# A change to a kernel

A Trainium2 kernel in Tile. Each change is traced through the code before it is run; then its result is given, and at the end why.

## The inputs

From the reference program:

~~~python
D_MODEL = 1024
BATCH = 1
SEQ = 256
DEPTH = 1
CHUNK = 64
CONV_A_GROUPS = 8
CONV_A_GROUP_DIM = D_MODEL // 16
CONV_A_DIM = CONV_A_GROUPS * CONV_A_GROUP_DIM
CONV_A_WIDTH = 3
DN_HEADS = 4
DN_HEAD_DIM = D_MODEL // 8
DN_DIM = DN_HEADS * DN_HEAD_DIM
DN_CONV_WIDTH = 4
MIX_DIM = CONV_A_DIM + DN_DIM
IN_PROJ_DIM = 3 * CONV_A_DIM + 4 * DN_DIM + 2 * DN_HEADS
N_GROUPS = 4
EXPERTS_PER_GROUP = 8
N_EXPERTS = N_GROUPS * EXPERTS_PER_GROUP
TOP_K = 2
EXPERT_FF = D_MODEL // 2
MOE_BLOCK = 128
EPS = 1e-6
DEPTH_2 = 2
N_EVEN = (DEPTH_2 + 1) // 2
N_ODD = DEPTH_2 // 2
RET_HEADS = 4
RET_DV = D_MODEL // 2 // RET_HEADS
RET_DK = RET_DV
ROPE_BASE = 10000.0
GLA_HEADS = 4
GLA_DV = D_MODEL // 2 // GLA_HEADS
GLA_DK = GLA_DV // 2
GLA_RANK = 16
GLA_TAU = 16.0
AB_IN = sum(AB_SIZES)
HGRN_DK = 128
HGRN_HEADS = D_MODEL // HGRN_DK
HGRN_DV = D_MODEL // HGRN_HEADS
C_IN = 4 * D_MODEL
D_FF = ((8 * D_MODEL // 3 + 255) // 256) * 256
N_EXPERTS_2 = 8
_drawn_inputs = setup_inputs
def setup_inputs(seed=0):
    out = dict(first_inputs(seed))
    for name, value in second_inputs(seed + 1).items():
        if name != "x":
            out[name + "_2"] = value
    return out
def setup_inputs(seed=0):
    import zlib
    import numpy as np
    out = dict(_drawn_inputs(seed))
    spreads = {}
    factors = {'norm_mix_g_2': 2.91,
     'norm_ffn_g_2': 9.13,
     'final_norm_g_2': 8.076,
     'gla_b_a2_2': 4.074,
     'ret_norm_g_2': 22.853,
     'gla_norm_g_2': 8.0,
     'hgrn_lb_logits_2': 8.0,
     'hgrn_norm_g_2': 30.417}
    for name, (base, spread) in spreads.items():
        noise = np.random.default_rng([zlib.crc32(name.encode()), seed]).standard_normal(out[name].shape)
        drawn = base * np.exp(spread * noise) if base else spread * noise
        out[name] = __import__('jax').numpy.asarray(drawn.astype(out[name].dtype))
    for name, factor in factors.items():
        out[name] = (out[name] * factor).astype(out[name].dtype)
    return out
~~~

## The kernel

This version passes the check below. Parts that the changes do not touch are left out, as marked.

~~~python
import math
from contextlib import ExitStack
import numpy as np
import concourse.bass as bass
import concourse.tile as tile
from concourse import mybir
from concourse.bass import ds
from concourse._compat import with_exitstack
F32 = mybir.dt.float32
F32R = mybir.dt.float32r
I32 = mybir.dt.int32
AF = mybir.ActivationFunctionType
# ... lines 13 to 16 left out
KD = 8
EPS = 1e-6
def _constants():
# ... lines 20 to 24 left out
    ca.append(np.broadcast_to(np.arange(1, 129, dtype=f), (128, 128)))
# ... lines 26 to 29 left out
    ca.append(sel)
    c_a = np.concatenate(ca, axis=1)
    cp1 = [upper, np.ones((128, 128), f), upper]
    for lev in range(7):
        s = 1 << lev
        same = (row // (2 * s)) == (col // (2 * s))
        cp1.append((same & ((row // s) % 2 == 0) & ((col // s) % 2 == 1)).astype(f))
    c_p1 = np.concatenate(cp1, axis=1)
    mm = []
    for lev in range(6, -1, -1):
        s = 1 << lev
        same = (row // s) == (col // s)
        odd = (col // s) % 2 == 1
        mm.append((same & np.where(odd, row <= col, row > col)).astype(f))
# ... lines 44 to 48 left out
    for lev in range(5, -1, -1):
        s = 1 << lev
        same = (j64 // (2 * s)) == (c64 // (2 * s))
        cp2.append((same & ((j64 // s) % 2 == 0) & ((c64 // s) % 2 == 1)).astype(f))
    cp2.append((j64 == c64).astype(f))
    lg = np.log1p(-np.exp2(-5.0 - np.arange(4)))
    for h in range(4):
        for jb, ib, w in ((0, 0, 256), (1, 1, 128)):
# ... lines 57 to 59 left out
            cp2.append(d.astype(f))
    cp2.append((((row + 64) % 128) == col).astype(f))
    inv = (np.float32(10000.0) ** (-np.arange(0, 128, 2, dtype=f) / f(128))).astype(f)
    sgn = np.where(p < 64, -1.0, 1.0).astype(f)
    cp2.append(np.stack([inv[p % 64], sgn], axis=1))
# ... lines 65 to 86 left out
def _layout(inputs):
    a = {k: np.asarray(v) for k, v in inputs.items()}
    def by_part(w):
        return np.ascontiguousarray(w.reshape(KD, 128, w.shape[1]).transpose(1, 0, 2).reshape(128, -1))
    cols = np.concatenate([a[n].reshape(-1, 128) for n, _ in _COLN], axis=0)
# ... lines 92 to 94 left out
    g["wba1"] = by_part(a["w_in"][0][:, 3584:3592])
    g["wba2"] = by_part(a["ab_w_in_2"][0][:, 3584:3600])
    g["rw1"] = by_part(np.concatenate([a["router_group_w"][0], a["router_expert_w"][0]], axis=1))
    g["rw2"] = by_part(a["moe_router_2"][0])
    g["wa2"] = np.concatenate([a["gla_w_a2_2"][0], a["gla_w_a2_2"][0], a["gla_b_a2_2"]], axis=0)
    g.update(_CONST)
    return g
@with_exitstack
def kernel_body(ctx: ExitStack, tc: tile.TileContext, I, out: bass.AP, dbg=None, stop=None):
    nc = tc.nc
# ... lines 105 to 111 stand in the diff
    PB = ctx.enter_context(tc.tile_pool(name="psb", bufs=2, space=bass.MemoryType.PSUM))
    PC = ctx.enter_context(tc.tile_pool(name="psc", bufs=4, space=bass.MemoryType.PSUM))
    def banks(**kinds):
        for kind, pools in kinds.items():
            PSP[kind] = [pools, 0]
    def bank(kind="ps", rot=None):
        e = rot or PSP[kind]
        pool = e[0][e[1] % len(e[0])]
        e[1] += 1
        return pool.tile([128, 512], F32, name=kind, tag="bank")
# ... lines 122 to 125 left out
    def bcast_rows(src, n):
        return bass.AP(tensor=src.tensor, offset=src.offset, ap=[[0, 128], [1, n]])
# ... lines 128 to 143 left out
    COLS = base.tile([128, I["cols"].shape[1]], F32, name="COLS")
# ... lines 145 to 150 left out
    small = ctx.enter_context(tc.tile_pool(name="small", bufs=2))
    b8 = ctx.enter_context(tc.tile_pool(name="b8", bufs=4))
    gbp = ctx.enter_context(tc.tile_pool(name="gbp", bufs=1))
    rtp = ctx.enter_context(tc.tile_pool(name="rtp", bufs=1))
    def big(dt=F32, name="b8"):
        return b8.tile([128, 2048], dt, name=name, tag="b8")
    def load_gain(src):
        gb = gbp.tile([128, D], F32, name="gb", tag="gb")
        nc.gpsimd.dma_start(gb, bcast_rows(src, D))
# ... lines 160 to 165 left out
    def warm(func, src):
        w = small.tile([128, 1], F32, name="warm")
        return S.activation(w, src, func)
    def square_sums(src, junk, ss, t, n):
        return S.activation(junk, src, AF.Square, accum_out=ss[:, t, n:n + 1])
# ... lines 171 to 179 left out
    def keep_busy(ps, src, n):
        for _ in range(n):
            tc.keep_in_program_order(PE.matmul(ps[:, 0:128], src, src, start=True, stop=True, skip_group_check=True))
    class Norm:
        def __init__(self, gain, pools, prior=None):
            self.gb = load_gain(gain)
            self.rot = [pools, 0]
            self.prior = None
            if prior is not None:
                both = big()
# ... lines 190 to 192 left out
        def begin(self, at_once=False):
            self.at_once = at_once
            self.busy = (ident, 0 if self.prior is None else 12)
# ... lines 196 to 199 left out
            self.H = big().rearrange("p (t d) -> p t d", t=2)
            self.xh = big(F32R, "xh").rearrange("p (k t) -> p k t", k=KD)
            self.xl = big(F32R, "xl").rearrange("p (k t) -> p k t", k=KD)
# ... lines 203 to 206 left out
            if self.prior is not None:
                self.ss1 = small.tile([128, 2, 2], F32, name="ss1")
                self.rs1 = small.tile([128, 2], F32, name="rs1")
        def stage(self, t, n):
            ns = slice(n * 512, n * 512 + 512)
# ... lines 212 to 214 left out
            if self.prior is None:
                square_sums(X[:, t, ns], junk, ss, t, n)
            else:
                z = self.Z[:, t * 512:t * 512 + 512]
                ss1, rs1 = self.ss1, self.rs1[:, c]
                square_sums(X[:, t, ns], junk, ss1, t, n)
                V.tensor_tensor(z, X[:, t, ns], self.prior[:, ns], op=ALU.mult)
                square_sums(z, junk, ss, t, n)
            if n == 0:
                if self.prior is None:
# ... lines 225 to 229 left out
                h = (V if self.at_once else G).tensor_tensor(H[:, t, ns], X[:, t, ns], self.gb[:, ns], op=ALU.mult)
# ... lines 231 to 233 left out
            if self.prior is not None:
                V.scalar_tensor_tensor(rs, ss1[:, t, 1:2], EPS / D, rs, op0=ALU.mult, op1=ALU.add)
            self.rooted = rms_cols(self.rs, ss, t)
            h = (V if t or self.prior is None else G).tensor_tensor(H[:, t, ns], X[:, t, ns], self.gb[:, ns],
# ... lines 238 to 249 left out
        def turn(self, t, dg, behind):
            for q in range(2):
# ... lines 252 to 254 left out
                for c in range(4):
                    k = 4 * q + c
                    PE.matmul(ps[:, c * 128:c * 128 + 128], self.H[:, t, k * 128:(k + 1) * 128], dg, start=(c == 0),
                              stop=True, skip_group_check=True)
                o = (slice(None), slice(4 * q, 4 * q + 4), slice(t * 128, t * 128 + 128))
                self.done = split(self.xh[o], self.xl[o], ps.rearrange("p (c t) -> p c t", c=4), behind=behind)[0]
# ... lines 261 to 267 left out
    class Route:
        def __init__(self, src, n, gcol, gain, pools, eighth):
            self.n, self.rot, self.eighth = n, [pools, 0], eighth
            self.rw = rtp.tile([128, KD, 36], F32, name="rw")[:, :, :n]
            tc.keep_in_program_order(nc.gpsimd.dma_start(self.rw, src.rearrange("p (k c) -> p k c", k=KD)))
            self.gb = load_gain(gain)
            G.tensor_tensor(self.rw, self.rw, gcol[:, :, None].to_broadcast([128, KD, n]), op=ALU.mult)
        def begin(self):
            self.H = big().rearrange("p (t d) -> p t d", t=2)
            self.HT = big().rearrange("p (k t) -> p k t", k=KD)
# ... lines 278 to 282 left out
        def stage(self, t, h):
            H, HT, rs, n = self.H, self.HT, self.rs, self.n
            ns = slice(h * 512, h * 512 + 512)
            square_sums(X[:, t, ns], self.junk, self.ss, t, h)
            o, x, g = H[:, t, ns], X[:, t, ns], self.gb[:, ns]
# ... lines 288 to 298 left out
                return
            self.rooted = None
            rms_cols(rs, self.ss, t)
            ps = bank("nt", self.rot)
            for k in range(KD):
                PE.matmul(ps[:, 0:n], HT[:, k, t * 128:t * 128 + 128], self.rw[:, k, :], start=(k == 0),
                          stop=(k == KD - 1))
            V.tensor_scalar(self.LG[:, t], ps[:, 0:n], rs[:, t:t + 1], None, op0=ALU.mult)
    def split(hi, lo, src, eng=None, behind=None):
        c = S.copy(hi, src)
# ... lines 309 to 315 stand in the diff
            assert shape == tuple(src.shape)
            return views
        return start_raw(src)
    def load_ahead(*srcs, after=None):
# ... lines 320 to 342 stand in the diff
        parts = []
        eng = G if ring["first"] else V
        ring["first"] = False
        for v in views:
            for i in range(0, v.shape[1], h):
                n = min(h, v.shape[1] - i)
                hi, lo = [wsp.tile([128, 1024], F32R, name=t, tag=t)[:, :n * b].rearrange("p (a b) -> p a b", a=n)
                          for t in ("whi", "wlo")]
                _, lo_i = split(hi, lo, v[:, i:i + n, :], eng if after is not None or len(parts) < 3 else V, ring["behind"] if eng is G and len(parts) >= ring["free"] else None)
                if eng is G and after is not None and len(parts) >= 2:
                    queue_behind(lo_i, after)
                parts.append((hi, lo))
# ... lines 355 to 358 left out
    def pick(parts, k):
        h = parts[0][0].shape[1]
# ... lines 361 to 364 left out
    def proj_fm(w, c0, n, xh, xl, sink, parts=None):
        parts = parts or split_w(load_raw(cols_of(w, c0, n)))
        nf = (n + 127) // 128
        pss = [bank("pj") for _ in range((nf + 1) // 2)]
        h = parts[0][0].shape[1]
        for k0 in range(0, KD, h):
            for f in range(nf):
                m = min(128, n - f * 128)
                o = pss[f // 2][:m, (f % 2) * 256:(f % 2) * 256 + 256]
                for k in range(k0, k0 + h):
                    hi, lo = pick(parts, k)
                    hi, lo = hi[:, f * 128:f * 128 + m], lo[:, f * 128:f * 128 + m]
                    PE.matmul(o, hi, xh[:, k, :], start=(k == 0 and f % 2 == 0), stop=False, skip_group_check=True)
                    PE.matmul(o, hi, xl[:, k, :], start=False, stop=False, skip_group_check=True)
                    PE.matmul(o, lo, xh[:, k, :], start=False, stop=(k == 7), skip_group_check=True)
        sink(pss)
    def proj_tm(w, c0, n, xh, xl, sink):
        parts = split_w(load_raw(cols_of(w, c0, n)))
        pss = [bank("pj") for _ in range(2)]
        h = parts[0][0].shape[1]
# ... lines 385 to 394 left out
    def out_acc(acc, w, r0, nk, yh, yl, k0, first, last, nxt=None):
        raw = load_raw(w[r0:r0 + 128 * nk, :].rearrange("(k p) c -> p k c", p=128))
        parts = split_w(raw)
        def part(k, t, n):
            hi, lo = pick(parts, k)
            ts = slice(t * 128, t * 128 + 128)
            ns = slice(n * 512, n * 512 + 512)
            o = acc[t][n]
            PE.matmul(o, yh[:, k0 + k, ts], hi[:, ns], start=(first and k == 0), stop=False)
            PE.matmul(o, yl[:, k0 + k, ts], hi[:, ns], start=False, stop=False)
            PE.matmul(o, yh[:, k0 + k, ts], lo[:, ns], start=False, stop=(last and k == nk - 1))
        if not last:
            for k in range(nk):
                for t in range(2):
                    for n in range(2):
                        part(k, t, n)
            return
        if nxt is not None:
            nxt.begin()
        for t in range(2):
            for n in range(2):
                for k in range(nk):
                    part(k, t, n)
                add_acc(acc, t, n, nxt)
    def add_acc(acc, t, n, nxt):
        xs_ = X[:, t, n * 512:(n + 1) * 512]
        V.tensor_tensor(xs_, xs_, acc[t][n], op=ALU.add)
        if nxt is not None:
            nxt.stage(t, n)
    def tok_sums(tiles, n, sel):
        ps = bank()
        for f, sq in enumerate(tiles):
            PE.matmul(ps[0:n, 0:256], sel(f, n), sq, start=(f == 0), stop=(f == len(tiles) - 1))
# ... lines 428 to 433 left out
    def bcast_tok(o, s, c):
        for t in range(2):
            PE.matmul(o[:, t * 128:t * 128 + 128], s[:, t, c:c + 1].to_broadcast([128, 128]), ident, start=True,
                      stop=True, skip_group_check=True)
    def mixer1(norm, nxt):
        es = ExitStack()
        banks(ps=[PA, PB], pj=[PC], acc=[PC])
        wk = es.enter_context(tc.tile_pool(name="p1", bufs=1))
        wk2 = es.enter_context(tc.tile_pool(name="p1b", bufs=2))
        env["sm"] = es.enter_context(tc.tile_pool(name="p1s", bufs=2))
# ... lines 444 to 450 left out
        load_ahead(cols_of(w_in, 1536, 512))
# ... lines 452 to 463 left out
        ps = bank()
        for k in range(KD):
            for x_ in (xh, xl):
                PE.matmul(ps[0:16, 0:256], wb[:, k].rearrange("p h c -> p (h c)"), x_[:, k, :],
                          start=(k == 0 and x_ is xh), stop=(k == KD - 1 and x_ is xl))
        baT = wk.tile([16, 256], F32, name="baT1")
        V.tensor_copy(baT, ps[0:16, 0:256])
        ps = bank()
# ... lines 472 to 491 left out
        for h in range(4):
# ... lines 493 to 496 left out
            PE.matmul(ps[:, 0:256], gm[:, 0], UU, start=True, stop=False, skip_group_check=True)
            PE.matmul(ps[:, 128:256], gt[:, 1, h:h + 1].to_broadcast([128, 128]), U, start=False, stop=False,
                      skip_group_check=True)
            PE.matmul(ps[:, 256:384], gm[:, 1], U, start=False, stop=True, skip_group_check=True)
# ... lines 501 to 530 left out
        sv = tok_sums(qs + squares(k), 8, sel_head)
# ... lines 532 to 534 left out
        V.tensor_scalar(rq2, sv[:, :, 0:4], EPS, 128.0, op0=ALU.add, op1=ALU.mult)
        V.reciprocal(rq2, rq2)
        V.tensor_scalar(nk, sv[:, :, 4:8], EPS, None, op0=ALU.add)
# ... lines 538 to 540 left out
        for h in range(4):
            pa, pk = bank(), bank()
            for dst, rhs in ((pk, k), (pa, q)):
                PE.matmul(dst[:, 0:256], k[:, h, 0:128], rhs[:, h, :], start=True, stop=True, skip_group_check=True)
                PE.matmul(dst[:, 256:384], k[:, h, 128:256], rhs[:, h, 128:256], start=True, stop=True,
                          skip_group_check=True)
# ... lines 547 to 556 left out
        def level(lev, b):
# ... lines 558 to 573 left out
            for h in range(4):
                PE.matmul(cols(ps[:, h * 128:(h + 1) * 128], 0), C[:, h], cols(Tm[:, b, h], 0), start=True, stop=True,
                          skip_group_check=True)
            S.copy(cols(flat(CTs), 0), cols(ps, 0))
            pp = bank()
            for h in range(4):
                PE.matmul(cols(pp[:, h * 128:(h + 1) * 128], 1), CTs[:, h], cols(Tt[:, b, h], 1), start=True, stop=True,
                          skip_group_check=True)
# ... lines 582 to 599 left out
        def delta():
# ... lines 601 to 603 left out
            for h in range(4):
                PE.matmul(ps[:, h * 128:(h + 1) * 128], Tt[:, 0, h], VT[:, 0, h], start=True, stop=True,
                          skip_group_check=True)
# ... lines 607 to 609 left out
            for h in range(4):
                PE.matmul(ps[:, h * 128:(h + 1) * 128], NT[:, h, 128:256], W0[:, h], start=True, stop=True,
                          skip_group_check=True)
            V.tensor_tensor(VT[:, 1], VT[:, 1], hv(ps), op=ALU.subtract)
            ps = bank()
            for h in range(4):
                PE.matmul(ps[:, h * 128:(h + 1) * 128], Tt[:, 1, h], VT[:, 1, h], start=True, stop=True,
                          skip_group_check=True)
# ... lines 618 to 621 left out
            for i in range(2):
                po = bank()
                for f in range(2):
                    h = 2 * i + f
                    PE.matmul(po[:, f * 256:f * 256 + 256], U0[:, h], AT[:, h, 0:256], start=(f == 0), stop=False,
                              skip_group_check=True)
                    PE.matmul(po[:, f * 256 + 128:f * 256 + 256], U1[:, h], AT[:, h, 256:384], start=False,
                              stop=(f == 1), skip_group_check=True)
                pos.append(po.rearrange("p (f t) -> p f t", f=2))
# ... lines 631 to 637 left out
        yh = big(F32R, "yh").rearrange("p (k t) -> p k t", k=KD)
        yl = big(F32R, "yl").rearrange("p (k t) -> p k t", k=KD)
# ... lines 640 to 675 left out
        acc = [[bank("acc") for _ in range(2)] for _ in range(2)]
# ... lines 677 to 680 left out
        for i in range(2):
            ps = bank()
            for f in range(2):
                for g in range(2):
                    for t in range(2):
                        c = 2 * (2 * i + f) + g
                        PE.matmul(ps[g * 64:g * 64 + 64, f * 256 + t * 128:f * 256 + t * 128 + 128],
                                  sa[:, t, c:c + 1].to_broadcast([128, 64]), ident, start=True, stop=True,
                                  skip_group_check=True)
# ... lines 690 to 696 left out
    def log1p_exp_negabs(a, shape, scratch=None):
        if scratch is None:
            e, u, d, z = [env["sm"].tile(shape, F32, name="l1_" + c) for c in "eudz"]
# ... lines 700 to 714 left out
    def first_max(src, nm):
        shape = list(src.shape)
        io = iom[:, None, :shape[-1]] if len(shape) == 3 else iom[:, None, None, :shape[-1]]
        io = io.to_broadcast(shape)
        def last(v):
            return (v[:, :, None] if len(shape) == 3 else v[:, :, :, None]).to_broadcast(shape)
        mx = env["sm"].tile(shape[:-1], F32, name=nm + "_mx")
        V.reduce_max(mx, src, axis=AX.X)
        eq = env["sm"].tile(shape, F32, name=nm + "_eq")
        V.tensor_tensor(eq, src, last(mx), op=ALU.is_equal)
        V.tensor_tensor(eq, eq, io, op=ALU.mult)
        mn = env["sm"].tile(shape[:-1], F32, name=nm + "_mn")
        V.tensor_reduce(mn, eq, axis=AX.X, op=ALU.min)
        oh = env["sm"].tile(shape, F32, name=nm + "_oh")
# ... lines 729 to 737 left out
    def positions_in_expert(SUr, C, n, pos1):
        ps = bank()
        PE.matmul(ps[:, 0:n], SUr[:, 0:128], C[:, 0], start=True, stop=True, skip_group_check=True)
        PE.matmul(ps[:, n:2 * n], SUr[:, 128:256], C[:, 0], start=True, stop=False, skip_group_check=True)
        PE.matmul(ps[:, n:2 * n], SUr[:, 0:128], C[:, 1], start=False, stop=True, skip_group_check=True)
# ... lines 743 to 754 left out
    def spare(dt, nm, tag):
        return wsp.tile([128, 1024], dt, name=nm, tag=tag)
    def overflow_experts(n_e, cap, route, pos1, Wt, wg, wu, wd, ff, tmp, HT, W):
# ... lines 758 to 761 left out
        for k in range(KD):
            ps = bank()
            for t in range(2):
                PE.matmul(ps[:, t * 128:t * 128 + 128], route.H[:, t, k * 128:(k + 1) * 128], dg[:, t], start=True,
                          stop=True, skip_group_check=True)
# ... lines 767 to 773 left out
        with tc.For_i(0, n_e, 1) as e:
# ... lines 775 to 781 left out
            def piece(src, i):
                G.dma_start(W[i % 2][:, None, :], src)
                return W[i % 2]
            for c in range(ff // 512):
                for t in range(2):
                    ts = slice(t * 128, t * 128 + 128)
                    pg, pu = bank(), bank()
                    for ps, w in ((pg, wg), (pu, wu)):
                        rows = w[ds(e, 1)].rearrange(by_chunk, k=KD)[:, :, c * 512:(c + 1) * 512]
                        for k in range(KD):
                            PE.matmul(ps, HT[k][:, ts], piece(rows[:, k:k + 1], k), start=(k == 0),
# ... lines 793 to 801 left out
                    dv = wd[ds(e, 1)].rearrange("o f d -> (o f) d")[c * 512:(c + 1) * 512, :]
# ... lines 803 to 807 left out
                                      piece(dv[:, k:k + 1, n * 512:(n + 1) * 512], k), start=(k == 0), stop=(k == 3))
                        xs_ = X[:, t, n * 512:(n + 1) * 512]
                        V.scalar_tensor_tensor(xs_, py, gc[:, t:t + 1], xs_, op0=ALU.mult, op1=ALU.add)
    def moe1(route, nxt):
        NE, CAP = 32, 32
        NQ = NE // 4
        es = ExitStack()
        banks(nt=[PA, PB], gu=[PA], py=[PB], ps=[PC])
        wk = es.enter_context(tc.tile_pool(name="m1", bufs=1))
        wk2 = es.enter_context(tc.tile_pool(name="m1b", bufs=2))
# ... lines 818 to 835 stand in the diff
        el = LG[:, :, 4:36].rearrange("p t (g e) -> p t g e", g=4)
        sm = env["sm"]
        m1, oh1 = first_max(el, "t1")
        rest = sm.tile([128, 2, 4, 8], F32, name="rest")
        V.scalar_tensor_tensor(rest, oh1, -3e38, el, op0=ALU.mult, op1=ALU.add)
        m2, oh2 = first_max(rest, "t2")
        gmx, ohg = first_max(gl, "g")
        ohg8 = ohg[:, :, :, None].to_broadcast([128, 2, 4, 8])
        C = wk.tile([128, 2, NE], F32R, name="C")
        Wt = wk.tile([128, 2, NE], F32, name="Wt")
        V.tensor_tensor(rest, oh1, oh2, op=ALU.add)
# ... lines 847 to 853 stand in the diff
            for t in range(2):
                V.tensor_tensor(PO[o][:, t], iota[:, None, :CAP].to_broadcast([128, 8, CAP]),
                                pos1[:, t, 8 * o:8 * o + 8, None].to_broadcast([128, 8, CAP]), op=ALU.is_equal)
                V.tensor_scalar(PO[o][:, t], PO[o][:, t], route.rs[:, t:t + 1], None, op0=ALU.mult)
            x = [spare(F32, "xg", "whi").rearrange("p (k s) -> p k s", k=4) for _ in range(2)]
            XG[o] = [x[k // 4][:, k % 4] for k in range(KD)]
        def weights():
            ge = sm.tile([128, 2, 4], F32, name="ge")
            tc.keep_in_program_order(V.tensor_tensor(ge, gl, bc(gmx, 4), op=ALU.subtract))
            S.activation(ge, ge, AF.Exp)
# ... lines 864 to 884 left out
            tc.keep_in_program_order(V.tensor_tensor(Wt.rearrange("p t (g e) -> p t g e", g=4), oh1, oh2, op=ALU.add))
        def gather(o, kq):
            ps = bank()
            for k in range(2):
                c = 128 * (2 * kq + k)
                for t in range(2):
                    PE.matmul(ps[:, k * 256:(k + 1) * 256], route.H[:, t, c:c + 128],
                              PO[o][:, t].rearrange("p e s -> p (e s)"), start=(t == 0 and k == 0), stop=(t == 1),
                              skip_group_check=True)
            for k in range(2):
# ... lines 895 to 910 stand in the diff
            hs = hq[:, :512]
            pg = bank("gu")
            four(pg, xg, s0, wg, q, before)
            S.activation(hs, pg, AF.Silu)
            pu = bank("gu")
            four(pu, xg, s0, wu, q)
            V.tensor_tensor(hs, hs, pu, op=ALU.mult)
            return hq
        def stage_h(hq):
            pt = bank()
# ... lines 921 to 925 left out
        def stage_down(q, hd, nx=None):
            pw = wk.tile([128, 2, 4, CAP], F32, name="pw", tag="pw")
            for t in range(2):
                V.tensor_tensor(pw[:, t], iota[:, None, :CAP].to_broadcast([128, 4, CAP]),
                                pos1[:, t, 4 * q:4 * q + 4, None].to_broadcast([128, 4, CAP]), op=ALU.is_equal)
            V.tensor_tensor(pw, pw, Wt[:, :, 4 * q:4 * q + 4, None].to_broadcast([128, 2, 4, CAP]), op=ALU.mult)
            pt = bank()
            for t in range(2):
                PE.transpose(pt[:, t * 128:(t + 1) * 128], pw[:, t].rearrange("p e s -> p (e s)"), ident)
            gt = wk.tile([128, 256], F32, name="gt_s")
            S.copy(gt, pt[:, :256])
# ... lines 937 to 948 stand in the diff
                ys = yq[:, n * 512:(n + 1) * 512]
                S.copy(ys, py[n])
                for t in range(2):
                    po = bank()
                    PE.matmul(po, gt[:, t * 128:(t + 1) * 128], ys, start=True, stop=True)
                    xs_ = X[:, t, n * 512:(n + 1) * 512]
                    V.tensor_tensor(xs_, xs_, po, op=ALU.add)
                    if nx is not None:
                        nx.stage(t, n)
# ... lines 958 to 970 stand in the diff
        weights()
        ci = largest_count(cnt)
        hs = stage_gu(0, lambda k: gather(0, k // 2))
        cv = nc.values_load(ci[0:1, 0:1], min_val=0, max_val=T)
        free = [spare(F32, "free", "whi") for _ in range(2)]
        fw = spare(F32, "fw", "wlo")
        with tc.If(cv > CAP):
            overflow_experts(NE, CAP, route, pos1, Wt, wg, wu, wd, 512,
                             lambda dt, nm: wk2.tile([128, 512], dt, name=nm, tag="tmp_o"),
                             [free[k // 4][:, (k % 4) * 256:(k % 4) * 256 + 256] for k in range(KD)],
                             [fw[:, :512], fw[:, 512:]])
        for q in range(NQ):
            if q % 2 == 0 and q + 2 < NQ:
                places(q // 2 + 1)
            hd = stage_h(hs)
            if q + 1 == NQ:
# ... lines 987 to 992 stand in the diff
                    for kq in range(4):
# ... lines 994 to 1004 stand in the diff
        def __init__(self, wk, wk2):
            self.wk, self.wk2 = wk, wk2
            self.M = wk.tile([128, 12 * 128], F32R, name="Mh")
            nc.gpsimd.dma_start(self.M, I["c_m"])
            self.n = 0
            self.STs = [wk.tile([128, 384], F32, name=f"ST{i}") for i in range(2)]
            for z in self.STs:
                G.memset(z[64:128, 0:64], 0.0)
                G.memset(z[64:128, 256:320], 0.0)
# ... lines 1014 to 1025 left out
        def weigh(self, A, kq):
            for lev in range(8):
# ... lines 1028 to 1031 left out
                src = bass.AP(tensor=base_ap.tensor, offset=base_ap.offset,
                              ap=[list(base_ap.ap[0]), [2 * s, n], [s + 256, 2], [1, s]])
                V.tensor_tensor(av, av, src, op=ALU.mult)
        def scores(self, A, kq, p0, pn):
# ... lines 1036 to 1039 left out
            PE.matmul(far[:, 0:128], A[ps, 0, 0:128], A[ps, 0, 128:256], start=True, stop=True, skip_group_check=True)
            for blk in range(2):
                PE.matmul(far[0:64, 128 + blk * 64:192 + blk * 64], A[ps, 1, blk * 128:blk * 128 + 64],
                          A[ps, 1, blk * 128 + 64:blk * 128 + 128], start=(blk == 0), stop=True, skip_group_check=True)
# ... lines 1044 to 1047 left out
            for blk in range(2):
                NW = self.wk.tile([128, 7, 64], F32, name="NW", tag="NW")
                nb = bank("sc")
                for lev in range(7):
                    for c in range(2):
# ... lines 1053 to 1057 left out
                        PE.matmul(nb[c * 64:c * 64 + 64, lev * 64:lev * 64 + 64], a, b, start=(lev == 0),
                                  stop=True, skip_group_check=True)
# ... lines 1060 to 1064 left out
        def out(self, o, ST, vt):
            PE.matmul(o, vt(0), ST[:, 0:256], start=True, stop=False, skip_group_check=True)
            PE.matmul(o[:, 128:256], vt(1), ST[:, 256:384], start=False, stop=True, skip_group_check=True)
# ... lines 1068 to 1079 left out
    def mixer2(norm, nxt):
        es = ExitStack()
        banks(dec=[PA], sc=[PB], ps=[PB], pj=[PC], acc=[PC])
        wk = es.enter_context(tc.tile_pool(name="p2", bufs=1))
        wk2 = es.enter_context(tc.tile_pool(name="p2b", bufs=2))
        env["sm"] = es.enter_context(tc.tile_pool(name="p2s", bufs=2))
        env["wk"] = wk
        w = I["ab_w_in_2"][0]
        ring["free"] = 1
        first = split_w(load_raw(cols_of(w, 2048, 512)))
        ring["free"] = 2
# ... lines 1091 to 1110 left out
        proj_fm(w, 2048, 512, xh, xl, bsink, first)
# ... lines 1112 to 1114 left out
        ps = bank()
        for k in range(KD):
            for x_ in (xh, xl):
                PE.matmul(ps[0:32, 0:256], wb[:, k].rearrange("p h c -> p (h c)"), x_[:, k, :],
                          start=(k == 0 and x_ is xh), stop=(k == KD - 1 and x_ is xl))
        S.copy(baT[0:32, :], ps[0:32, 0:256])
        ps = bank()
        for t in range(2):
            PE.matmul(ps[:, t * 256:(t + 1) * 256], baT[0:33, t * 128:(t + 1) * 128], wa2[0:33, :], start=(t == 0),
                      stop=True, skip_group_check=True)
# ... lines 1125 to 1133 left out
        for f in range(2):
            A.append(hier.decays(lfh[:, :, f * 128:(f + 1) * 128], lfl[:, :, f * 128:(f + 1) * 128], 1.0 / 16))
# ... lines 1136 to 1177 left out
        yh = big(F32R, "yh").rearrange("p (k t) -> p k t", k=KD)
        yl = big(F32R, "yl").rearrange("p (k t) -> p k t", k=KD)
# ... lines 1180 to 1200 left out
        for h in range(4):
            q, k = QK[0][:, h, :], QK[1][:, h, :]
            ps = bank("sc")
            PE.matmul(ps[:, 0:256], k[:, 0:128], q, start=True, stop=True, skip_group_check=True)
            PE.matmul(ps[:, 256:384], k[:, 128:256], q[:, 128:256], start=False, stop=True, skip_group_check=True)
# ... lines 1206 to 1212 left out
        acc = [[bank("acc") for _ in range(2)] for _ in range(2)]
# ... lines 1214 to 1216 left out
    def ffn2(norm, nxt):
        es = ExitStack()
        banks(acc=[PA, PA, PB, PB], pj=[PC])
        wk2 = es.enter_context(tc.tile_pool(name="ff", bufs=2))
        xh, xl = norm.result()
        wg, wu, wd = I["ffn_w_gate_2"][0], I["ffn_w_up_2"][0], I["ffn_w_down_2"][0]
        ff = wg.shape[1]
        acc = [[bank("acc") for _ in range(2)] for _ in range(2)]
        blocks = [(c0, min(512, ff - c0) // 128) for c0 in range(0, ff, 512)]
        def gate(i):
# ... lines 1227 to 1231 left out
            proj_fm(wg, c0, 128 * nf, xh, xl, sink)
            return sg
        def up(i, sg):
# ... lines 1235 to 1242 left out
            proj_fm(wu, c0, 128 * nf, xh, xl, sink)
            return hh, hl
        sg = gate(0)
        for i, (c0, nf) in enumerate(blocks):
# ... lines 1247 to 1250 left out
            out_acc(acc, wd, c0, nf, *hid, 0, i == 0, last, nxt() if last and nxt else None)
        es.close()
    def mixer3(norm, nxt):
        es = ExitStack()
        banks(dec=[PA], sc=[PB], ps=[PB], pj=[PC], acc=[PC])
        wk = es.enter_context(tc.tile_pool(name="p3", bufs=1))
        wk2 = es.enter_context(tc.tile_pool(name="p3b", bufs=2))
        env["sm"] = es.enter_context(tc.tile_pool(name="p3s", bufs=2))
# ... lines 1259 to 1267 left out
        for i, L in enumerate((L0, L1)):
# ... lines 1269 to 1286 left out
        yh = big(F32R, "yh").rearrange("p (k t) -> p k t", k=KD)
        yl = big(F32R, "yl").rearrange("p (k t) -> p k t", k=KD)
# ... lines 1289 to 1347 left out
        s0 = head_scales(heads(0))
# ... lines 1349 to 1351 left out
        gate_out(O, 0, s0, yh, yl)
        proj_g(1)
        gate_out(O, 4, s1, yh, yl)
        acc = [[bank("acc") for _ in range(2)] for _ in range(2)]
        for g in range(2):
            out_acc(acc, I["c_w_out_2"][0], 512 * g, 4, yh, yl, 4 * g, g == 0, g == 1, nxt() if g and nxt else None)
        es.close()
    def moe2(route, nxt):
        NE, CAP = 8, 96
        NS = CAP // 32
        es = ExitStack()
        banks(gu=[PC, PC, PA], ps=[PB])
        wk = es.enter_context(tc.tile_pool(name="m2", bufs=1))
        wk2 = es.enter_context(tc.tile_pool(name="m2b", bufs=2))
        wk3 = es.enter_context(tc.tile_pool(name="m2h", bufs=NS))
        env["sm"] = es.enter_context(tc.tile_pool(name="m2s", bufs=1))
# ... lines 1368 to 1375 stand in the diff
        assert ff == 3584
        def gu_src(w, e, f, k):
            return w[e].rearrange("(k p) f -> p k f", k=KD)[:, k:k + 1, F0[f]:F0[f] + 4 * WID[f]]
        def d_src(e, i):
            return wd[e, 256 * i:256 * i + 256, :].rearrange("(p r) d -> p r d", r=2)
        def strip(raw, c):
            return raw.rearrange("p (m c j) -> p c m j", c=4, j=64)[:, c]
        load_ahead(*[gu_src(w, 0, 0, k) for w in (wg, wu) for k in range(KD)])
        SUr = strict_ones(wk)
        LG = route.LG
        m1, oh1 = first_max(LG, "t1")
# ... lines 1387 to 1403 left out
        PO, XG, GTE = {}, {}, {}
        todo = []
        def step(k=1):
            for _ in range(2 if k else 0):
                if todo:
                    todo.pop(0)()
        def places(g):
            PO[g] = spare(F32, "P2", "wlo")[:, :4 * CAP].rearrange("p (t e s) -> p t e s", t=2, e=2)
# ... lines 1412 to 1415 left out
            x = [spare(F32, "xg2", "whi") for _ in range(2)]
# ... lines 1417 to 1423 left out
        def gates(e):
# ... lines 1425 to 1430 left out
            for t in range(2):
                PE.matmul(pt[:CAP, 256:257], P[:, t], Wt[:, t, e:e + 1], start=(t == 0), stop=(t == 1),
                          skip_group_check=True)
# ... lines 1434 to 1438 left out
        def product(e, f, w):
            W, xg, s0 = WID[f], XG[e // 2], (e % 2) * CAP
            ps = [bank("gu") for _ in range(NS)]
            def mult(k, groups):
                for s in groups:
                    for c in range(4):
                        PE.matmul(ps[s][32 * c:32 * c + 32, :W], xg[k][:, s0 + 32 * s:s0 + 32 * s + 32],
                                  strip(raws[k], c), start=(k == 0), stop=(k == KD - 1), skip_group_check=True)
            raws = [load_raw(gu_src(w, e, f, k))[0][:, 0] for k in range(KD)]
# ... lines 1448 to 1452 left out
        def third(e, ps, work):
            if ps is not None:
# ... lines 1455 to 1457 left out
        def hidden(e, f):
            W = WID[f]
            pg = product(e, f, wg)
            hs = [wk3.tile([128, 512], F32, name="hs2", tag="hs2") for _ in range(NS)]
            for s in range(NS):
                S.activation(hs[s][:, :W], pg[s][:, :W], AF.Silu)
            pu = product(e, f, wu)
# ... lines 1465 to 1470 left out
        def down(e, HT):
            py = [bank("gu") for _ in range(NS)]
            raws = {}
            def mult(i, groups):
                for s in groups:
                    for n in range(2):
                        for r in range(2):
                            g = 32 * (2 * n + r)
                            PE.matmul(py[s][g:g + 32, :], HT[i // 8][:, 2 * (i % 8) + r, 32 * s:32 * s + 32],
                                      raws[i][:, r, n * 512:(n + 1) * 512], start=(i == 0), stop=(i == 13),
                                      skip_group_check=True)
            for h in range(2):
                part = range(7 * h, 7 * h + 7)
                raws.update((i, load_raw(d_src(e, i))[0]) for i in part)
                third(e, None if h else py[2], lambda: [mult(i, [2]) for i in part])
                for i in part:
# ... lines 1487 to 1489 left out
            y = spare(F32, "y2", "wlo").rearrange("p (n c) -> p n c", n=2)
            yh, yl = [spare(F32R, n, "wlo").rearrange("p (n c) -> p n c", n=2) for n in ("yh2", "yl2")]
# ... lines 1492 to 1505 left out
            for n in range(2):
                for t in range(2):
                    todo.append(lambda n=n, t=t: scatter(n, t))
# ... lines 1509 to 1515 left out
        _, CNT = nc.values_load_multi_w_load_instructions(
            ce[0:1, :], min_val=0, max_val=T,
            skip_runtime_bounds_check_because="the counts are compared with constants and address nothing")
        flat = [spare(F32, "y2", "wlo") for _ in range(2)]
        last = spare(F32, "y2", "wlo").rearrange("p (n c) -> p n c", n=2)
        with tc.If(CNT[NE] > CAP):
            overflow_experts(NE, CAP, route, pos1, Wt, wg, wu, wd, ff,
                             lambda dt, nm: wk3.tile([128, 512], dt, name=nm, tag="hs2"),
                             [flat[k // 4][:, (k % 4) * 256:(k % 4) * 256 + 256] for k in range(KD)],
                             [last[:, i] for i in range(2)])
        for e in range(NE):
            todo.append(lambda e=e: gates(e))
            if e % 2 and e + 1 < NE:
                todo.append(lambda g=e // 2 + 1: places(g))
                todo.extend(lambda g=e // 2 + 1, k=k: gather(g, k) for k in range(KD))
# ... lines 1531 to 1543 stand in the diff
        H = big().rearrange("p (t d) -> p t d", t=2)
        Y = big().rearrange("p (t d) -> p t d", t=2)
        ss = small.tile([128, 2, 2], F32, name="ss")
        rs = small.tile([128, 2], F32, name="rs")
        ov = out[0].rearrange("(t p) d -> p t d", p=128)
        for n in range(2):
            ns = slice(n * 512, n * 512 + 512)
            for t in range(2):
                tc.keep_in_program_order(square_sums(X[:, t, ns], H[:, t, ns], ss, t, n))
                if n == 0:
                    rms_first(rs, ss, t)
                    G.tensor_tensor(Y[:, t, ns], X[:, t, ns], gb[:, ns], op=ALU.mult)
        for t in range(2):
            rms_cols(rs, ss, t)
            for n in range(2):
                ns = slice(n * 512, n * 512 + 512)
                if n:
                    V.scalar_tensor_tensor(Y[:, t, ns], X[:, t, ns], rs[:, t:t + 1], gb[:, ns], op0=ALU.mult,
                                           op1=ALU.mult)
                else:
                    S.activation(Y[:, t, ns], Y[:, t, ns], AF.Copy, scale=rs[:, t:t + 1])
                (nc.scalar if n else nc.sync).dma_start(ov[:, t, ns], Y[:, t, ns])
    def done():
        nc.sync.dma_start(out[0].rearrange("(t p) d -> p t d", p=128), X)
    def norm_of(g, pools, prior=None):
        return lambda: Norm(g, pools, prior)
    def route_of(src, n, gcol, g, eighth):
        return lambda: Route(src, n, gcol, g, [PA, PB], eighth)
# ... lines 1572 to 1579 left out
    only = stop[5:] if stop is not None and stop.startswith("only:") else None
    cur = None
    for i, (nm, phase, make) in enumerate(phases):
        if only is not None and nm != only:
            continue
        if cur is None:
# ... lines 1586 to 1591 left out
        def nxt():
            made.append(phases[i + 1][2]())
            return made[0]
        ring["first"], ring["behind"] = True, cur.done if i == 0 else cur.rooted
        last = i + 1 == len(phases) or stop == nm or only is not None
        phase(cur, None if last else nxt)
        cur = None if last else made[0]
        if stop is not None and (stop == nm or only is not None):
            return done()
    final_norm(I["final_norm_g_2"])
_OUTS = [((1, 256, 1024), 'float32')]
def kernel(**inputs):
# ... lines 1604 to 1607 left out
    for name, a in _layout(inputs).items():
        arrays[f"in_{name}_dram"] = a
        aps[name] = nc.dram_tensor(f"in_{name}_dram", a.shape, mybir.dt.from_np(a.dtype), kind="ExternalInput").ap()
    shape, dtype = _OUTS[0]
    out = nc.dram_tensor("out_0_dram", shape, mybir.dt.from_np(np.dtype(dtype)), kind="ExternalOutput").ap()
# ... lines 1613 to 1616 left out
~~~

## The check

Each version is built for the chip and then run in the instruction-level simulator with its race detector on. The run must end, and the outputs must be finite and agree with the reference within bounds. A version can fail by a data race, a semaphore race, a deadlock, NaN or inf, wrong values, a read of memory that it has not written, or a refusal by the build. The simulator fills memory that was never written with NaN and refuses most reads of bytes that still belong to an earlier tile. Tile gives a tile its slot at its first write; tiles of one tag take their slots in the order in which the code first writes them, while other ready work may be reordered; a deadlock over slots is found when the kernel is built.

## Change 1, to the kernel above

~~~diff
--- before.py
+++ after.py
@@ -105,7 +105,7 @@
     dbg = dbg or {}
     PE, V, S, G = nc.tensor, nc.vector, nc.scalar, nc.gpsimd
     base = ctx.enter_context(tc.tile_pool(name="base", bufs=1))
-    wraw = ctx.enter_context(tc.tile_pool(name="wraw", bufs=6))
+    wraw = ctx.enter_context(tc.tile_pool(name="wraw", bufs=3))
     wsp = ctx.enter_context(tc.tile_pool(name="wsp", bufs=4))
     PSP, env = {}, {}
     PA = ctx.enter_context(tc.tile_pool(name="psa", bufs=2, space=bass.MemoryType.PSUM))
@@ -309,7 +309,27 @@
         if behind is not None:
             queue_behind(c, behind)
         return c, (eng or V).tensor_tensor(lo, src, hi.bitcast(F32), op=ALU.subtract)
-    ring = {"pools": [wraw] * 6, "i": 0, "ahead": [], "first": False, "behind": None, "free": 2}
+    ring = {"pools": [wraw], "i": 0, "half": None, "ahead": [], "first": False, "behind": None, "free": 2}
+    def take(pools):
+        ring["pools"], ring["i"], ring["half"] = pools, 0, None
+    def next_pool():
+        ring["i"] += 1
+        return ring["pools"][(ring["i"] - 1) % len(ring["pools"])]
+    def wide(pool):
+        return pool.tile([128, 4096], F32, name="raw", tag="raw")
+    def room():
+        if ring["half"] is not None:
+            h, ring["half"] = ring["half"], None
+            return h
+        pool = next_pool()
+        if pool is wraw:
+            w = wide(pool)
+            ring["half"] = w[:, 2048:]
+            return w[:, :2048]
+        return pool.tile([128, 2048], F32, name="raw", tag="b8" if pool is b8 else "raw")
+    def rooms_of_4096():
+        pool = next_pool()
+        return [big() for _ in range(2)] if pool is b8 else [wide(pool)]
     def load_raw(src):
         if ring["ahead"]:
             shape, views = ring["ahead"].pop(0)
@@ -320,23 +340,28 @@
         for src in srcs:
             ring["ahead"].append((tuple(src.shape), start_raw(src, after)))
     def start_raw(src, after=None):
-        if len(src.shape) == 4:
-            srcs = [src[:, i] for i in range(src.shape[1])]
-        else:
-            rows = min(2048 // src.shape[2], src.shape[1])
-            srcs = [src[:, i:i + rows] for i in range(0, src.shape[1], rows)]
+        rows = min(2048 // src.shape[2], src.shape[1])
         views = []
-        for sv in srcs:
-            pool = ring["pools"][ring["i"] % len(ring["pools"])]
-            raw = pool.tile([128, 2048], F32, name="raw", tag="b8" if pool is b8 else "raw")
-            ring["i"] += 1
-            v = raw[:, :sv.shape[1] * sv.shape[2]].rearrange("p (a b) -> p a b", a=sv.shape[1])
+        for r in range(0, src.shape[1], rows):
+            sv = src[:, r:r + rows]
+            v = room()[:, :sv.shape[1] * sv.shape[2]].rearrange("p (a b) -> p a b", a=sv.shape[1])
             i = nc.sync.dma_start(v, sv)
             if after is not None:
                 tc.add_manual_dep(i.ins, after.ins.name, mybir.DependencyInfo(
                     mybir.DependencyClass.Sync, mybir.DependencyReason.DATA))
             views.append(v)
         return views
+    def start_wide(src, tiles=None):
+        tiles = tiles or rooms_of_4096()
+        n = src.shape[1] // len(tiles)
+        views = [t.rearrange("p (a b) -> p a b", a=n) for t in tiles]
+        for i, v in enumerate(views):
+            nc.sync.dma_start(v, src[:, i * n:i * n + n])
+        return views
+    def load_wide(src):
+        views = ring["ahead"].pop(0) if ring["ahead"] else start_wide(src)
+        n = src.shape[1] // len(views)
+        return lambda r: views[r // n][:, r % n]
     def split_w(views, after=None):
         b = views[0].shape[2]
         h = max(1, 1024 // b)
@@ -818,18 +843,14 @@
         env["sm"] = es.enter_context(tc.tile_pool(name="m1s", bufs=1))
         env["wk"] = wk
         xes = ExitStack()
-        xraw = xes.enter_context(tc.tile_pool(name="m1raw", bufs=8))
-        ring["pools"] = [wraw] * 6 + [xraw] * 8 + [b8] * 3
-        ring["i"] = 0
+        xraw = xes.enter_context(tc.tile_pool(name="m1raw", bufs=4))
+        take([wraw] * 3 + [xraw] * 4 + [b8])
         wg, wu, wd = I["w_gate"][0], I["w_up"][0], I["w_down"][0]
-        def gu_piece(w, e, h):
-            return w[e].rearrange("(p k) f -> p k f", k=KD)[:, 4 * h:4 * h + 4, :]
-        def d_piece(e, h, by_rows):
-            v = wd[e].rearrange("(p k) c -> p k c", k=4)
-            return v[:, 2 * h:2 * h + 2, :] if by_rows else v[:, :, h * 512:(h + 1) * 512]
-        def gu_order(q):
-            return [(w, 4 * q + 2 * b + e, h) for w in (wg, wu) for b in range(2) for h in range(2) for e in range(2)]
-        load_ahead(*[gu_piece(*x) for x in gu_order(0)])
+        def gu_piece(w, e):
+            return w[e].rearrange("(p k) f -> p k f", k=KD)
+        def d_piece(e):
+            return wd[e].rearrange("(p k) c -> p k c", k=4)
+        ring["ahead"].extend(start_wide(gu_piece(w, e)) for w in (wg, wu) for e in range(4))
         SUr = strict_ones(wk, "pw")
         LG = route.LG
         gl = LG[:, :, 0:4]
@@ -847,7 +868,7 @@
         V.tensor_tensor(C.rearrange("p t (g e) -> p t g e", g=4), rest, ohg8, op=ALU.mult)
         pos1 = wk.tile([128, 2, NE], F32, name="pos1")
         cnt = positions_in_expert(SUr, C, NE, pos1)
-        load_ahead(d_piece(0, 0, True))
+        ring["ahead"].append(start_wide(d_piece(0), [spare(F32, "ex", tag) for tag in ("whi", "wlo", "whi", "wlo")]))
         PO, XG = {}, {}
         def places(o):
             PO[o] = wk2.tile([128, 2, 8, CAP], F32, name="P")
@@ -895,16 +916,14 @@
                 (S.copy if k else V.tensor_copy)(XG[o][2 * kq + k], ps[:, k * 256:(k + 1) * 256])
         def four(ps, xg, s0, w, q, before=None):
             for b in range(2):
-                for h in range(2):
-                    raw = [load_raw(gu_piece(w, 4 * q + 2 * b + e, h))[0] for e in range(2)]
-                    for k in range(4):
-                        if before is not None and b == 0 and k % 2 == 0:
-                            before(4 * h + k)
-                        for e in range(2):
-                            j = 2 * b + e
-                            PE.matmul(ps[32 * j:32 * j + 32, :], xg[4 * h + k][:, s0 + 32 * j:s0 + 32 * j + 32],
-                                      raw[e][:, k], start=(h == 0 and k == 0), stop=(h == 1 and k == 3),
-                                      skip_group_check=True)
+                raw = [load_wide(gu_piece(w, 4 * q + 2 * b + e)) for e in range(2)]
+                for k in range(KD):
+                    if before is not None and b == 0 and k % 2 == 0:
+                        before(k)
+                    for e in range(2):
+                        j = 2 * b + e
+                        PE.matmul(ps[32 * j:32 * j + 32, :], xg[k][:, s0 + 32 * j:s0 + 32 * j + 32], raw[e](k),
+                                  start=(k == 0), stop=(k == KD - 1), skip_group_check=True)
         def stage_gu(q, before=None):
             xg, s0 = XG[q // 2], (q % 2) * 128
             hq = spare(F32, "hq", "wlo")
@@ -937,12 +956,12 @@
             last = q + 1 == NQ
             py = [bank("py") for _ in range(2)]
             yq = spare(F32, "yq", "wlo")
-            def part(raw, b, ks, ns):
-                for kk, k in enumerate(ks):
+            def part(raw, b, ns):
+                for k in range(4):
                     for n in ns:
                         for e in range(2):
                             j = 2 * b + e
-                            w = raw[e][:, kk, 512 * n:512 * n + 512] if len(ns) == 2 else raw[e][:, kk]
+                            w = raw[e](k)[:, 512 * n:512 * n + 512] if len(ns) == 2 else raw[e][:, k]
                             PE.matmul(py[n][32 * j:32 * j + 32, :], hd[:, k, 32 * j:32 * j + 32], w, start=(k == 0),
                                       stop=(k == 3), skip_group_check=True)
             def scatter(n):
@@ -958,13 +977,12 @@
             if last:
                 for n in range(2):
                     for b in range(2):
-                        part([load_raw(d_piece(4 * q + 2 * b + e, n, False))[0] for e in range(2)], b, range(4), [n])
+                        part([load_raw(d_piece(4 * q + 2 * b + e)[:, :, n * 512:(n + 1) * 512])[0] for e in range(2)],
+                             b, [n])
                     scatter(n)
                 return
             for b in range(2):
-                for h in range(2):
-                    part([load_raw(d_piece(4 * q + 2 * b + e, h, True))[0] for e in range(2)], b,
-                         (2 * h, 2 * h + 1), (0, 1))
+                part([load_wide(d_piece(4 * q + 2 * b + e)) for e in range(2)], b, (0, 1))
             for n in range(2):
                 scatter(n)
         places(0)
@@ -987,6 +1005,7 @@
                 nx = nxt and nxt()
                 if nx is not None:
                     nx.begin()
+                take([wraw])
                 stage_down(q, hd, nx)
             else:
                 if q % 2 == 0 and q + 2 < NQ:
@@ -994,11 +1013,10 @@
                         gather(q // 2 + 1, kq)
                 stage_down(q, hd)
                 if q + 2 == NQ:
-                    ring["pools"] = [wraw] * 6 + [xraw] * 8
+                    ring["pools"] = [wraw] * 3 + [xraw] * 4
                 hs = stage_gu(q + 1)
         xes.close()
-        ring["pools"] = [wraw] * 6
-        ring["i"] = 0
+        take([wraw])
         es.close()
     CAT_S = [64, 32, 16, 8, 4, 2, 1]
     class Hier:
@@ -1368,8 +1386,7 @@
         env["wk"] = wk
         xes = ExitStack()
         xraw = xes.enter_context(tc.tile_pool(name="m2raw", bufs=7))
-        ring["pools"] = [wraw] * 6 + [xraw] * 7 + [b8] * 3
-        ring["i"] = 0
+        take([wraw] * 3 + [xraw] * 7 + [b8] * 3)
         wg, wu, wd = I["moe_w_gate_2"][0], I["moe_w_up_2"][0], I["moe_w_down_2"][0]
         ff = wg.shape[2]
         WID, F0 = (512, 384), (0, 2048)
@@ -1531,13 +1548,12 @@
             HT = [hidden(e, f) for f in range(2)]
             if e + 1 == NE:
                 tc.keep_in_program_order(warm(AF.Sqrt, one1))
-                ring["pools"] = [wraw] * 6 + [xraw] * 7
+                ring["pools"] = [wraw] * 3 + [xraw] * 7
             down(e, HT)
         while todo:
             step()
         xes.close()
-        ring["pools"] = [wraw] * 6
-        ring["i"] = 0
+        take([wraw])
         es.close()
     def final_norm(g):
         gb = load_gain(g)
~~~

### Trace

**1. Hunks, in order.**
- `wraw` goes from 6 to 3 buffers, and its tiles become `[128, 4096]` through `wide`.
- `ring` gains `half`; `take`, `next_pool`, `room` and `rooms_of_4096` are new.
- `start_raw` draws from `room()` and loses its 4-D branch. `start_wide` and `load_wide` are new.
- `moe1`: `m1raw` goes from 8 to 4 buffers, the ring becomes `[wraw]*3+[xraw]*4+[b8]`, pieces are whole experts, and eight are loaded ahead.
- `d_piece(0)` is loaded ahead into four `wsp` tiles, tags `whi, wlo, whi, wlo`.
- `four`, `part` and the last `stage_down` are re-indexed, with `take([wraw])` before the last one.
- `moe2`: the ring holds 3 `wraw` entries; resets go through `take`.

**2. Space.** `wraw` was 6 × 8 KiB and is now 3 × 16 KiB, 48 KiB per partition both times. `m1raw` was 8 × 8 and is now 4 × 16, 64 KiB both times. `m2raw` keeps 7 tiles of `[128, 2048]`, since `room` gives the 4096 form only when `pool is wraw`. There is no growth.

**3. Halves in `room`.** Trips: call 1 takes `wide(wraw)` and returns columns 0..2047; call 2 returns 2048..4095; call 3 takes the next tile. Is a half ever read unwritten? Each returned view is written by the `dma_start` in `start_raw` before it is appended to `views`. A half dropped by `take` has no reader. In `moe2`, 16 loads ahead draw 6 halves, 7 `xraw` and 3 `b8` tiles, 16 in all. This closes.

**4. Odd counts.** In `ffn2`, 2816 columns give five blocks of 512 and one of 256; the last block's gate, up and down take one room each, so `mixer3` starts on a second half. A wide tile then waits for both halves' readers. Those readers come from earlier loads in the code, and nothing printed makes them depend on the new load. No cycle shows here.

**5. Indices of `load_wide`.** For a gate piece, `src.shape[1]` is 8. One 4096 tile gives n = 8 and `views[0][:, k]` of shape [128, 512]. A `b8` pair gives n = 4: k = 0 reads view 0 row 0, k = 5 reads view 1 row 1, k = 7 reads view 1 row 3. For `d_piece(0)` there are four views with n = 1, so `views[k][:, 0]` is [128, 1024], then sliced by `512 * n`. In the last stage `raw[e][:, k]` comes from a [128, 4, 512] view. All legal.

**6. Order of `ahead`.** Entries are wg 0..3, wu 0..3, then `d_piece(0)`. `stage_gu(0)` pops wg (0,1), (2,3), then wu likewise; `stage_down(0)` pops the ninth for e = 0. No printed `load_raw` falls between to unpack a wide entry as `shape, views`. Correct.

**7. Matmul flags.** `start=(k == 0)` and `stop=(k == KD - 1)` reproduce the old h/k pairs, and `before` still sees 0, 2, 4, 6. Per 32-column group the sequence is unchanged.

**8. `b8` in `moe1`.** `Route.begin` takes H and HT; the eighth piece takes two more, filling the 4 slots. The next pair comes at ring index 15. HT ends with the router logits, and the first pair ends with `stage_gu(0)`. H, which `gather` reads until q = 4, leaves three slots to the pairs. This closes.

**9. `wsp`, tag `wlo`.** `wsp` has `bufs=4` per tag. Before the overflow block ends the live tiles are ex1, ex3, `hq` and `fw`. That is 4, an exact fit.

**10. `wsp`, tag `whi`.** In order of first write:
- ex0 and ex2, written by the DMAs of `start_wide(d_piece(0), ...)`;
- the two `xg` tiles of `places(0)`, filled by `gather(0, ...)` inside `stage_gu(0)`;
- the two `free` tiles, passed to `overflow_experts` as `HT` and written inside `with tc.If(cv > CAP)`.

Six tiles share four slots. Can two be released before the `If` needs them? Before the change only `xg` and `free` stood here, 2 + 2 = 4.

**11. Release of ex0 and ex2.** Their readers are the matmuls in `part` of `stage_down(0)`, `hd[:, k, ...]` against `raw[e](k)`. These stand after the `If`, but other ready work may be reordered, so could they run first? They need `hd = stage_h(hs)`, and `stage_h` begins with `pt = bank()`. The default kind is `ps`, which in `moe1` is `[PC]`, tag `bank`. `overflow_experts` also calls `bank()`, so its `PC` tiles come earlier in the code under that tag. Tiles of one tag are first written in code order, so `pt` comes after the overflow's banks. Those are written inside the `If`, which is scheduled as one unit, and that unit cannot proceed without slots for `free`. Thus `free` waits for ex0/ex2, they wait for `hd`, `hd` waits for `pt`, and `pt` waits for the block that writes `free`. The cycle is closed.

**12. Release of `xg` instead.** `XG[0]` serves q = 0 and q = 1 (`XG[q // 2]`), so its last reader is `stage_gu(1)`. Could that run ahead of the `If`? Ring indices: 8, 9, 10 are d pieces 1..3 in `wraw`; wg of q = 1 takes 11..14 (`xraw`); wu takes 15 (`b8`), then 16, 17, 18 in `wraw`. Index 16 needs a `wraw` slot, and all three hold d pieces whose readers need `hd`. So wu of q = 1 cannot finish and `XG[0]` stays held. This exit is blocked too.

**13. Does a false condition help?** If `cv <= CAP` at run time the block is skipped, but its instructions and the slots of `free` are still placed when the kernel is built. The count at run time does not matter.

**14. Unseen lines.** Lines 758 to 773, which fill `HT`, are not printed. `HT[k][:, ts]` is an operand in the loop, all eight k span both `free` tiles, and the call stands inside the `If`; the first write can only lie there.

**15. Remaining place.** The last `stage_down` draws 8 rooms, 4 wide tiles over 3 slots. The fourth waits for the first tile's matmuls, which do not depend on it. No further fault.

**16. Weighing.** Indexing, sizes, halves and flags hold. The one fault is the loading ahead of `d_piece(0)` into `whi` tiles: six tiles live over four slots at the overflow block, with both ways of releasing two of them behind that block. It does not depend on data, and a cycle over slots is found at build. The forecast is a deadlock.

Verdict before the run: it deadlocks (chance of passing: 9 in 100).

### Result

The version deadlocked.

~~~text
DeadlockException: Deadlock detected!
Tile pw_2489 (needed by I-2490, InstTensorTensor from kernel.py::948) is waiting for a slot of tag 'pw' (without tag= or offset=, a tile's tag is its name) of pool 'm1' (bufs=1); all of that tag's slots are held by pw_2332.
Tile P_2997 (needed by I-2998, InstTensorTensor from kernel.py::876) is waiting for a slot of tag 'P' (without tag= or offset=, a tile's tag is its name) of pool 'm1b' (bufs=2); all of that tag's slots are held by P_2291, P_2642.
Tile free_2100 (needed by I-2103, BassTileConditionalBlock from kernel.py::995) is waiting for a slot of tag 'whi' of pool 'wsp' (bufs=4); all of that tag's slots are held by ex_1945, ex_1947, xg_1958, xg_1959.
Tile raw_2444 (needed by I-2445, InstDMACopy from kernel.py::359) is waiting for a slot of tag 'raw' (without tag= or offset=, a tile's tag is its name) of pool 'wraw' (bufs=3); all of that tag's slots are held by raw_2344, raw_2362, raw_2364.
Tile b8_2558 (needed by I-2560, InstDMACopy from kernel.py::359) is waiting for a slot of tag 'b8' (without tag= or offset=, a tile's tag is its name) of pool 'b8' (bufs=4); all of that tag's slots are held by b8_1749, b8_2440, b8_2441, b8_2557.
Tile raw_2601 (needed by I-2602, InstDMACopy from kernel.py::359) is waiting for a slot of tag 'raw' (without tag= or offset=, a tile's tag is its name) of pool 'm1raw' (bufs=4); all of that tag's slots are held by raw_2501, raw_2503, raw_2521, raw_2523.
If the tiles on a line above must be live at the same time, raise bufs= for their tag or give some of them another tag.
  line 1629, in kernel: with tile.TileContext(nc) as tc:
~~~

## Trying a fix

Steps 10 to 12 found this fault. In the `whi` line, `ex_1945` and `ex_1947` are ex0 and ex2, `xg_1958` and `xg_1959` belong to `places(0)`, and `free_2100` is refused for the conditional block. The `start_wide(d_piece(0), ...)` line must stop claiming `whi`.

~~~diff
--- before.py
+++ after.py
@@ -869,5 +869,4 @@
         pos1 = wk.tile([128, 2, NE], F32, name="pos1")
         cnt = positions_in_expert(SUr, C, NE, pos1)
-        ring["ahead"].append(start_wide(d_piece(0), [spare(F32, "ex", tag) for tag in ("whi", "wlo", "whi", "wlo")]))
         PO, XG = {}, {}
         def places(o):
@@ -990,4 +989,5 @@
         ci = largest_count(cnt)
         hs = stage_gu(0, lambda k: gather(0, k // 2))
+        ring["ahead"].append(start_wide(d_piece(0)))
         cv = nc.values_load(ci[0:1, 0:1], min_val=0, max_val=T)
         free = [spare(F32, "free", "whi") for _ in range(2)]
~~~

At the conditional block `whi` now holds two `xg` and two `free` tiles, exactly 4, and `wlo` needs only `hq` and `fw`. The first down piece draws ring index 8, a `wraw` slot whose gate readers already stand before it in the code. Later indices move by one; a `b8` pair can carry a down piece, where n = 2 indexes rightly. Shared halves in phases with left-out loads remain the chief risk. Chance of passing: 80 in 100.

The patched version passed the check.

The run confirms that with `whi` free of `ex` tiles the kernel builds and the check passes; it tested both edits together, and not on a chip. The patch cures the fault. The cause's "must stop claiming `whi`" is too strong: another tag for `free` could also make room for the slots, if SBUF has the space, which the printed lines do not show. Given up is the early start of `d_piece(0)`, now drawn after `stage_gu(0)` in the code, still before the overflow block.

## Why change 1 failed

Tile gives slots at first write, in code order within a tag, and schedules an `If` block as one unit, so the block needs its slots even when the condition would be false at run time. The slot count comes from `wsp`, `bufs=4` per tag. Before the change the early down load drew from the ring and `whi` held only `xg` and `free` there. That `pt` waits behind the overflow's banks remains likely, since the message prints no `bank` line.

On a chip. The build stops while the instructions are being ordered, so no program exists and nothing reaches a chip.

The trace in hindsight. Steps 10 to 12 decided it, and the message bears out the count. Step 14 misstates what is printed: lines 762 to 766, with the overflow's `ps = bank()`, stand in the listing, and only 758 to 761 and 767 to 773 are left out. Its inference about where `free` is first written rested on unprinted lines; the message settles it by naming a conditional block as the needer.

Step 4's claim that `mixer3` "starts on a second half" rests on the parity of unprinted loads; the pass of the patched version settles only that no failure follows.

To carry over. When a prefetch is moved into slots of a shared tag, count that tag's live tiles wherever a later tile of it is first written, a conditional block included. If they exceed `bufs`, enough of the earlier tiles must have last readers that do not wait for that first write or for the block that holds it.
